# A change to a kernel

A Trainium2 kernel in raw Bass. Each change is traced through the code before it is run; then its result is given, and at the end why.

## The inputs

From the reference program:

~~~python
D_MODEL = 1024
BATCH = 1
SEQ = 512
DEPTH = 1
GRID_W = 64
HEAD_DIM = 64
ATTN_WIDTH = D_MODEL // 2
N_ATTN_HEADS = ATTN_WIDTH // HEAD_DIM
N_KV_HEADS = N_ATTN_HEADS // 4
KV_WIDTH = N_KV_HEADS * HEAD_DIM
SSM_WIDTH = D_MODEL // 2
SSM_HEAD_DIM = 64
SSM_HEADS = SSM_WIDTH // SSM_HEAD_DIM
SSM_GROUPS = 2
SSM_STATE = 128
SSM_CHUNK = 128
CONV_K = 5
XBC_WIDTH = SSM_WIDTH + 2 * SSM_GROUPS * SSM_STATE
D_MIX = ATTN_WIDTH + SSM_WIDTH
IN_SPLITS = (ATTN_WIDTH,
             ATTN_WIDTH + KV_WIDTH,
             ATTN_WIDTH + 2 * KV_WIDTH,
             ATTN_WIDTH + 2 * KV_WIDTH + SSM_WIDTH,
             ATTN_WIDTH + 2 * KV_WIDTH + SSM_WIDTH + XBC_WIDTH)
IN_WIDTH = IN_SPLITS[-1] + 2 * SSM_HEADS
Q_BLOCK = 128
ROPE_THETA = 10000.0
ROPE_AXIS_DIM = HEAD_DIM // 2
N_EXPERTS = 32
TOP_K = 4
D_EXPERT = D_MODEL
SWIGLU_LIMIT = 7.0
SWIGLU_ALPHA = 1.702
MOE_BLOCK = 128
EPS = 1e-6
kernel_name = "hymba_ssd_axial_gqa_moe_encoder"
_drawn_inputs = setup_inputs
def setup_inputs(seed: int = 0) -> dict:
    key = jax.random.key(seed)
    ks = jax.random.split(key, 24)
    f32 = jnp.float32
    nrm = lambda k, shape, s: jax.random.normal(k, shape, f32) * s
    gain = lambda k, shape: 1.0 + 0.02 * jax.random.normal(k, shape, f32)
    dt0 = jnp.exp(jax.random.uniform(ks[7], (DEPTH, 2, SSM_HEADS), f32) * (math.log(0.1) - math.log(0.001)) + math.log(0.001))
    return {
        "x": nrm(ks[0], (BATCH, SEQ, D_MODEL), 1.0),
        "norm_mix": gain(ks[1], (DEPTH, D_MODEL)),
        "w_in": nrm(ks[2], (DEPTH, D_MODEL, IN_WIDTH), D_MODEL ** -0.5),
        "q_norm": gain(ks[3], (DEPTH, HEAD_DIM)),
        "k_norm": gain(ks[4], (DEPTH, HEAD_DIM)),
        "conv_w": nrm(ks[5], (DEPTH, CONV_K, XBC_WIDTH), CONV_K ** -0.5),
        "conv_b": nrm(ks[6], (DEPTH, XBC_WIDTH), 0.02),
        "dt_bias": dt0 + jnp.log(-jnp.expm1(-dt0)),
        "a_log": jnp.log(jax.random.uniform(ks[8], (DEPTH, 2, SSM_HEADS), f32, 1.0, 16.0)),
        "d_skip": gain(ks[9], (DEPTH, SSM_HEADS)),
        "ssm_norm": gain(ks[10], (DEPTH, SSM_WIDTH)),
        "attn_norm": gain(ks[11], (DEPTH, ATTN_WIDTH)),
        "w_out": nrm(ks[12], (DEPTH, D_MIX, D_MODEL), D_MIX ** -0.5),
        "norm_ffn": gain(ks[13], (DEPTH, D_MODEL)),
        "w_router": nrm(ks[14], (DEPTH, D_MODEL, N_EXPERTS), D_MODEL ** -0.5),
        "b_router": nrm(ks[15], (DEPTH, N_EXPERTS), 0.01),
        "w_gate": nrm(ks[16], (DEPTH, N_EXPERTS, D_MODEL, D_EXPERT), D_MODEL ** -0.5),
        "b_gate": nrm(ks[17], (DEPTH, N_EXPERTS, D_EXPERT), 0.01),
        "w_up": nrm(ks[18], (DEPTH, N_EXPERTS, D_MODEL, D_EXPERT), D_MODEL ** -0.5),
        "b_up": nrm(ks[19], (DEPTH, N_EXPERTS, D_EXPERT), 0.01),
        "w_down": nrm(ks[20], (DEPTH, N_EXPERTS, D_EXPERT, D_MODEL), D_EXPERT ** -0.5),
        "b_down": nrm(ks[21], (DEPTH, N_EXPERTS, D_MODEL), 0.01),
    }
def setup_inputs(seed=0):
    import zlib
    import numpy as np
    out = dict(_drawn_inputs(seed))
    spreads = {}
    factors = {'d_skip': 13.317, 'b_router': 2.782, 'b_gate': 8.0, 'b_up': 24.381, 'b_down': 8.0}
    for name, (base, spread) in spreads.items():
        noise = np.random.default_rng([zlib.crc32(name.encode()), seed]).standard_normal(out[name].shape)
        drawn = base * np.exp(spread * noise) if base else spread * noise
        out[name] = __import__('jax').numpy.asarray(drawn.astype(out[name].dtype))
    for name, factor in factors.items():
        out[name] = (out[name] * factor).astype(out[name].dtype)
    return out
~~~

## The kernel

This version passes the check below. Parts that the changes do not touch are left out, as marked.

~~~python
import concourse.bass as bass
from concourse import mybir
from collections import namedtuple
from contextlib import ExitStack
import numpy as np
F32 = mybir.dt.float32
F32R = mybir.dt.float32r
I32 = mybir.dt.int32
U32 = mybir.dt.uint32
ALU = mybir.AluOpType
ACT = mybir.ActivationFunctionType
AX = mybir.AxisListType
P = 128
SEQ, DM = 512, 1024
NT = SEQ // P
KT = DM // P
HD = 64
NH, NKV = 8, 2
SH, SG, SN = 8, 2, 128
HPG = SH // SG
AW = NH * HD
KVW = NKV * HD
SW = SH * HD
GW = SW // SG
# ... lines 25 to 29 left out
INW = DT0 + 2 * SH
CT = XBC // P
NE, TOPK = 32, 4
# ... lines 33 to 40 left out
SLOT = 4096
# ... lines 42 to 49 left out
FIXED = 2
PACE = 2.65
def positions():
    rest, order, work = list(range(FIXED, NE)), list(range(FIXED)), sum(RANK_GROUPS[:FIXED])
# ... lines 54 to 71 left out
VISITS, AT = visits()
NV = len(VISITS)
# ... lines 74 to 106 left out
    return out + [(2, NE - 1, r) for r in range(PIECES)]
TURNING = turning_uses()
# ... lines 109 to 115 stand in the diff
C_GM = C_REP + P
C_EPS = C_GM + MAX_GROUPS
C_ROW = C_EPS + 1
# ... lines 119 to 124 left out
C_TOK = C_KROW + NE
C_FOLD = C_TOK + NT
# ... lines 127 to 129 left out
def constants():
# ... lines 131 to 155 left out
    first = np.maximum(FIXED - row, 0) * f(1 << 15) - row
# ... lines 157 to 161 left out
def units():
# ... lines 163 to 170 left out
    for c in range(NT):
        u += decay_units(c + 1) + [f"yd{c}"] + [f"sf{c}"] * (c < NT - 1) + [f"sb{c}"] * (c > 0)
    for s in range(STEPS):
        if s < NPAIR:
# ... lines 175 to 185 stand in the diff
def decay_units(c):
# ... lines 187 to 196 stand in the diff
    with ctx:
        def sem(name):
            return ctx.enter_context(nc.semaphore(name))
        big = ctx.enter_context(nc.sbuf_tensor("ring", [P, 8 * SLOT], F32))
        ring, rows = big[:, 0:6 * SLOT], big[:, 6 * SLOT:8 * SLOT]
# ... lines 202 to 204 left out
        def take(n):
            at[0] += n
            assert at[0] <= REST, at[0]
            return rest[:, at[0] - n:at[0]]
        def cut(ap, *sizes):
            names = "abcd"[:len(sizes)]
            return ap.rearrange(f"p ({' '.join(names)}) -> p {' '.join(names)}", **dict(zip(names, sizes)))
        const = take(C_END)
        c_le, c_ge, c_gt, c_lt, ident, ones, iota = (const[:, n * P:(n + 1) * P] for n in range(7))
        cos_t = cut(const[:, C_COS:C_SIN], NT, HD)
        sin_t = cut(const[:, C_SIN:C_END], NT, HD)
        eps_c, row_c, tok_c = const[:, C_EPS:C_EPS + 1], const[:, C_ROW:C_ROW + 1], const[:, C_TOK:C_FOLD]
        one_c = ones[:, 0:1]
# ... lines 218 to 222 left out
        dtb, alog, dsk = take(2 * SH), take(2 * SH), take(SH)
# ... lines 224 to 227 left out
        pc_att, pc_ssm, pc_ffn = pcol[:, 56:60], pcol[:, 60:64], pcol[:, 64:72]
        hTm = cut(rows[:, 0:SLOT], KT, SEQ)
# ... lines 230 to 236 left out
        probsT = [cut(xsb_w[:, 2048 + n * 512:2560 + n * 512], NT, P) for n in range(4)]
        xc_w = take(CT * SEQ)
        xc = cut(xc_w, CT, SEQ)
        zs_w = take(NT * SW)
        zs = cut(zs_w, NT, SW)
        vs_w = take(NT * KVW)
        vs = cut(vs_w, NT, KVW)
# ... lines 244 to 250 left out
        xs = cut(xs_w, NT, SW)
# ... lines 252 to 256 left out
        ytmp = [xpad_w[:, n * 512:n * 512 + 512] for n in range(2)]
        QKW = (NH + NKV) * HD
        qk_w = take(3 * QKW + 2 * KVW)
# ... lines 260 to 273 stand in the diff
        nmx = take(NT); ws = cut(take(NT * TOPK), NT, TOPK); wsum = take(NT); wrec = take(NT)
        items_f = cut(take(2 * IW), 2, IW)
        expert_i, over_i = take(NE), take(IW)
# ... lines 277 to 302 left out
        w_in = cut(ring[:, 0:KT * INW], KT, INW)
        x1 = cut(ring[:, SLOT:2 * SLOT], NT, DM)
        prev_w = ring[:, 2 * SLOT:2 * SLOT + 3072]
# ... lines 306 to 320 stand in the diff
        bank = [pair[n // 2][:, n % 2 * 512:n % 2 * 512 + 512] for n in range(8)]
        RINGB = 7
        order = units()
        where = {u: divmod(n, RINGB) for n, u in enumerate(order)}
# ... lines 325 to 327 left out
        def wait_full(eng, u):
            turn, b = where[u]
            eng.wait_ge(psum_full[b], turn + 1)
            return bank[b]
        def freed(ins, u):
            ins.then_inc(psum_free[where[u][1]], 1)
        def wait_taken(eng, u):
            turn, b = where[u]
            eng.wait_ge(psum_free[b], turn + 1)
# ... lines 337 to 343 stand in the diff
        s_conv, s_sgx, s_xc = sem("conv_ready"), sem("conv_sigmoid"), sem("xc_ready")
        s_dta, s_dtl, s_da = sem("dt_abs"), sem("dt_log"), sem("da_ready")
        s_sm, s_g = sem("scaled_mask"), sem("decay_ready")
        s_xdt, s_prev = sem("xdt_ready"), sem("prev_ready")
        s_qss, s_qrs, s_rot = sem("qk_copied"), sem("qk_rstd"), sem("qk_rotated")
        s_qsq = sem("qk_squares")
        s_zsig = sem("z_sigmoid")
# ... lines 351 to 358 stand in the diff
        s_wrg = sem("router_gained")
        s_key, s_prm, s_ovf = sem("keys_compared"), sem("order_columns"), sem("overflow_columns")
# ... lines 361 to 371 left out
        s_sgin, s_sg, s_act_, s_y, s_scat = (sem("gate_clamped"), sem("gate_sigmoid"), sem("act_ready"),
                                             sem("y_ready"), sem("scattered"))
        s_dvo, s_done, s_moves = sem("overflow_chain"), sem("overflow_done"), sem("pool_moves")
        w_in_d = d["w_in"][0].rearrange("(k p) n -> p k n", p=P)
        w_out_d = d["w_out"][0].rearrange("(k p) n -> p k n", p=P)
        x_d = d["x"][0].rearrange("(t p) n -> t p n", p=P)
        out_d = out[0]
        hn_d = hn
# ... lines 380 to 382 left out
        def over(ap, k):
            return ap.unsqueeze(2).to_broadcast([P, ap.shape[1], k])
# ... lines 385 to 389 left out
        BIASES = ("b_gate", "b_up", "b_down")
# ... lines 391 to 395 left out
        scattered = [sum(VISITS[w][1] for w in range(v)) for v in range(NV + 1)]
# ... lines 397 to 476 left out
        def _(sp):
            def load(n, e):
                m, j, r = STREAM[n]
                turn, slot = at_piece[m, j, r]
                if turn:
                    piece_used(sp, n - NRING)
                sp.dma_start(pieces[slot], piece_source(m, e, r)).then_inc(s_raw[slot], 16)
            sp.dma_start(const, d["const"]).then_inc(s_const, 16)
            for t in range(NT):
                sp.dma_start(xsb[:, t, :], x_d[t]).then_inc(s_x[t], 16)
            for name, r0, n in (("norm_mix", 0, 8), ("conv_b", 8, 8), ("conv_w", 16, 40),
                                ("attn_norm", 56, 4), ("ssm_norm", 60, 4), ("norm_ffn", 64, 8)):
                src = d[name][0]
                if name == "conv_w":
                    src = src.rearrange("k (c p) -> (k c) p", p=P)
                else:
                    src = src.rearrange("(c p) -> c p", p=P)
# ... lines 494 to 499 stand in the diff
                                     (dsk, d["d_skip"][0]), (brow, d["b_router"][0]),
# ... lines 501 to 537 stand in the diff
                m, j, r = STREAM[n]
                if j not in held:
                    if j == FIXED:
                        sp.wait_ge(s_tab, 1)
                    held[j] = position_expert(sp, j)
                load(n, held[j])
            sp.wait_ge(s_over, 1)
            def over_loads(q):
                sp.wait_ge(s_done, q + 1)
                e = over_expert(sp, q)
                for m in range(3):
                    src = d[BIASES[m]][0, e]
                    for k in range(NQ):
                        sp.dma_start(bias_x[k * TOK:(k + 1) * TOK, m * QW:(m + 1) * QW],
                                     bc(src[k * QW:(k + 1) * QW], TOK)).then_inc(s_bover, 16)
# ... lines 553 to 558 left out
        def _(pool):
# ... lines 560 to 562 left out
            for c in range(NT):
                for di, mask in enumerate((c_gt, c_lt)):
                    for g in range(SG):
# ... lines 566 to 570 left out
                        nc.gpsimd.tensor_tensor(
                            out=sm[k % 2], in0=times(mask, HPG),
                            in1=over(da[:, c, di * SH + g * HPG:di * SH + (g + 1) * HPG], P),
# ... lines 574 to 583 stand in the diff
            p = nc.gpsimd
            p.tensor_copy(payload[:, :, :, 0], over(tok_c, NE)).then_inc(s_pay, 1)
            pool.wait_ge(s_hst, 16 * NT)
            def gather(vi):
# ... lines 588 to 590 left out
                if not isinstance(vi.n, int):
                    pool.sem_inc(s_moves, 1)
# ... lines 593 to 617 left out
            pool.wait_ge(s_ost, 16 * NT)
            for j in range(NE + 1):
                if j + 2 < NE:
                    for vi in visit_at[j + 2]:
                        gather(vi)
# ... lines 623 to 638 stand in the diff
            def link(ins):
                chain[0] += 1
                ins.then_inc(s_act, 1)
                act.wait_ge(s_act, chain[0])
            def rms(out, ss, n):
                link(nc.scalar.activation(out, ss, ACT.Ln, scale=1.0 / n, bias=eps_c))
                return nc.scalar.activation(out, out, ACT.Exp, scale=-0.5)
# ... lines 646 to 651 left out
            rms(rstd, ssq, DM).then_inc(s_rstd, 1)
# ... lines 653 to 671 left out
            def copy_out(u, dst, n=512):
                ps = wait_full(act, u)
                src = ps[:, 0:n]
                if len(dst.shape) == 3:
                    src = cut(src, dst.shape[1], dst.shape[2])
                freed(nc.scalar.activation(dst, src, ACT.Copy), u)
# ... lines 678 to 723 left out
            copy_out("z1", zs[:, 1, :])
            copy_out("z2", zs[:, 2, :])
            copy_out("z3", zs[:, 3, :])
# ... lines 727 to 741 stand in the diff
                        wait_full(act, f"p{s - 2}b")
                    for h in range(2):
                        ps = wait_full(act, f"s{s}{'ab'[h]}")
                        head = s % 4 * 2 + h
                        freed(nc.scalar.activation(probs[s % 2 * 2 + h], ps[:, :], ACT.Exp, scale=HD ** -0.5,
                                                   bias=nb[s % 2][:, h:h + 1],
                                                   accum_out=sums[:, s // 4 % 2, head:head + 1]), f"s{s}{'ab'[h]}")
                if 1 <= s <= NPAIR:
                    n = s - 1
                    if n >= 2:
# ... lines 752 to 772 stand in the diff
                    if t:
                        wait_full(act, f"lg{t - 1}")
                        act.wait_ge(s_hst, 16 * t)
# ... lines 776 to 781 left out
                    rms(nrs[:, 2, t:t + 1], nss[:, 2, t:t + 1], DM).then_inc(s_x1n, 1)
            act.wait_ge(s_h, NT)
            act.dma_start(hn_d[(NT - 1) * P:NT * P, :], hrw).then_inc(s_hst, 16)
# ... lines 785 to 809 left out
            def weigh(vi):
                wait_unit_taken(act, vi.units[2])
                for g in range(vi.G):
                    y = yrow_b[vi.b][:, g * QW:(g + 1) * QW]
                    ins = nc.scalar.activation(y, y, ACT.Copy, scale=wv[vi.ring][:, g:g + 1])
                ins.then_inc(s_y, 1)
# ... lines 816 to 839 left out
        def _(dve):
            v = nc.vector
            chain = [0]
            def link(ins):
                chain[0] += 1
                ins.then_inc(s_dve, 1)
                dve.wait_ge(s_dve, chain[0])
            def tt(out, a, b, op=ALU.mult):
                return v.tensor_tensor(out=out, in0=a, in1=b, op=op)
# ... lines 849 to 883 left out
            for n, ch in enumerate(CHANNELS):
# ... lines 885 to 888 left out
                for j in range(1, CONV):
                    ins = v.scalar_tensor_tensor(out=acc, in0=xpad[:, n % 2, j:j + SEQ],
# ... lines 891 to 919 left out
            def by_head(ap):
                return cut(ap, SH, HD)
# ... lines 922 to 969 left out
            for c in range(NT):
# ... lines 971 to 997 stand in the diff
                v.tensor_reduce(out=msk[:, t, :], in_=chosen[:, t, :, :].rearrange("p k e -> p e k"), axis=AX.X,
                                op=ALU.add).then_inc(s_cnt, 1)
            def weigh(t):
                dve.wait_ge(s_rte, t + 1)
                link(v.reciprocal(wrec[:, t:t + 1], wsum[:, t:t + 1]))
                link(v.tensor_scalar(out=ws[:, t, :], in0=ws[:, t, :], scalar1=wrec[:, t:t + 1], scalar2=None,
                                     op0=ALU.mult))
                link(tt(weighed[:, t, :, :], chosen[:, t, :, :], over(ws[:, t, :], NE)))
                link(v.tensor_reduce(out=payload[:, t, :, 1], in_=weighed[:, t, :, :].rearrange("p k e -> p e k"),
                                     axis=AX.X, op=ALU.add))
# ... lines 1008 to 1010 left out
            def onehot_tiles(vi, e, tiles):
                c = vi.G * TOK
                buf = cut((onehot_x if vi.off else onehot)[:, 0:NT * c], NT, c)
                for t in tiles:
                    v.tensor_scalar(out=buf[:, t, :], in0=iota[:, 0:c], scalar1=vi.off + 1.0,
                                    scalar2=posm[:, t, bass.ds(e, 1)], op0=ALU.add, op1=ALU.is_equal)
            for s in range(STEPS):
                if s < NPAIR:
                    if s >= 2:
                        wait_taken(dve, f"s{s - 2}b")
                    for h in range(2):
                        ps = wait_full(dve, f"s{s}{'ab'[h]}")
                        ins = v.reduce_max(nb[s % 2][:, h:h + 1], ps[:, :], AX.X)
                    link(ins)
                    v.tensor_scalar(out=nb[s % 2], in0=nb[s % 2], scalar1=-HD ** -0.5, scalar2=None,
                                    op0=ALU.mult).then_inc(s_nb, 1)
                if 1 <= s <= NPAIR:
                    n = s - 1
                    if n >= 2:
# ... lines 1030 to 1080 stand in the diff
                    if t == 0:
# ... lines 1082 to 1089 stand in the diff
                    wait_taken(dve, f"lg{t}")
                    link(v.max(m8[:, t, :], lg[:, t, :]))
                    v.tensor_scalar(out=nmx[:, t:t + 1], in0=m8[:, t, 0:1], scalar1=-1.0, scalar2=None,
                                    op0=ALU.mult).then_inc(s_rt, 1)
# ... lines 1094 to 1272 left out
        def _(pe):
            T = nc.tensor
            def begin(u):
                turn, b = where[u]
                if turn:
                    pe.wait_ge(psum_free[b], turn)
                return bank[b]
            def end(ins, u):
                ins.then_inc(psum_full[where[u][1]], 1)
            def transposes(u, ins_):
                ps = begin(u)
                for n, a in enumerate(ins_):
                    k = a.shape[0]
                    last = T.transpose(ps[:, n * P:n * P + k], a, ident[0:k, 0:k])
                end(last, u)
# ... lines 1288 to 1316 left out
            def project(u, t, a, b, src=None, w=None):
                src, w = (hTm, w_in) if src is None else (src, w)
                ps = begin(u)
                for k in range(KT):
                    last = T.matmul(ps[:, 0:b - a], src[:, k, t * P:(t + 1) * P], w[:, k, a:b],
                                    start=(k == 0), stop=(k == KT - 1))
                end(last, u)
# ... lines 1324 to 1394 left out
            def attend(p):
                i, j = divmod(p, 4)
                if i and j == 0:
# ... lines 1398 to 1410 stand in the diff
                for t in range(NT - 1):
                    for k in range(t + 1):
                        last = T.matmul(ps[:, t * NE:(t + 1) * NE], ones if k < t else c_lt, msk[:, k, :],
                                        start=(k == 0), stop=(k == t))
                end(last, "cue")
            for t in range(NT):
                wait_taken(pe, f"tk{t}")
            for s in range(STEPS):
                if s < NPAIR:
                    i, j = divmod(s, 4)
                    pss = [begin(f"s{s}{h}") for h in "ab"]
                    for h in range(2):
                        r = slice(h * HD, (h + 1) * HD)
                        end(T.matmul(pss[h][:, :], qT[r, j, i * P:(i + 1) * P], kT[r, 2 * j // (NH // NKV), :],
                                     start=True, stop=True), f"s{s}{'ab'[h]}")
                if 1 <= s <= NPAIR:
                    for h in range(2):
# ... lines 1428 to 1437 stand in the diff
                            ps = begin(f"{name}{c}")
                            for g in range(SG):
# ... lines 1440 to 1473 stand in the diff
                    for k in range(KT):
                        if k == KT // 2:
                            wait_taken(pe, f"th{t}b")
# ... lines 1477 to 1629 left out
def kernel(**inputs):
# ... lines 1631 to 1640 left out
    hn = nc.dram_tensor("normed_rows", (SEQ, DM), F32, kind="Internal").ap()
# ... lines 1642 to 1644 left out
~~~

## The check

Each version is built for the chip and then run in the instruction-level simulator with its race detector on. The run must end, and the outputs must be finite and agree with the reference within bounds. A version can fail by a data race, a semaphore race, a deadlock, NaN or inf, wrong values, a read of memory that it has not written, or a refusal by the build. The simulator fills memory that was never written with NaN and refuses most reads of bytes that still belong to an earlier tile.

## Change 1, to the kernel above

~~~diff
--- before.py
+++ after.py
@@ -109,7 +109,7 @@
 UNITS = product_units()
 STREAM = weight_stream()
 SETS = 3
-RING_AT = (0, 1, 16, 4, 5, 14, 15, 6, 7, 8, 9, 12, 13, 2, 3, 10, 11)
+RING_AT = (0, 1, 12, 13, 16, 4, 5, 6, 7, 8, 2, 14, 15, 9, 10, 3, 11)
 OVER_USES = [("d", 0), ("r", 0), ("x", 0), ("x", 1), ("a", 0), ("a", 1)]
 C_LE, C_GE, C_GT, C_LT, C_ID, C_ONE, C_IOTA = (n * P for n in range(7))
 C_REP = 7 * P
@@ -175,11 +175,18 @@
             u += [f"s{s}a", f"s{s}b"]
         if 1 <= s <= NPAIR:
             u += [f"p{s - 1}a", f"p{s - 1}b"]
-        if s % 4 == 3 and s < NPAIR:
-            u += [f"yf{s // 4}"] * (s // 4 > 0) + [f"yb{s // 4}"] * (s // 4 < NT - 1)
-        for first, names in ((TM, ("tm{}a", "tm{}b")), (OP, ("op{}a", "op{}b", "th{}a")), (TH, ("th{}b",)), (LG, ("lg{}",))):
-            if turn_at(s, first) is not None:
-                t = turn_at(s, first)
+        if turn_at(s, RS, 4) is not None:
+            u += [f"rs{turn_at(s, RS, 4)}"]
+        if turn_at(s, TS, 2) is not None:
+            u += [f"ts{turn_at(s, TS, 2)}"]
+        if turn_at(s, YO, 2) is not None:
+            i = turn_at(s, YO, 2)
+            u += [f"yf{i}"] * (i > 0) + [f"yb{i}"] * (i < NT - 1)
+        if turn_at(s, OS, 2) is not None:
+            u += [f"os{turn_at(s, OS, 2)}{h}" for h in "ab"]
+        for first, names in ((OP, ("an{}", "op{}a", "op{}b", "th{}a")), (TH, ("th{}b",)), (LG, ("lg{}",))):
+            if turn_at(s, first, 4) is not None:
+                t = turn_at(s, first, 4)
                 for name in names:
                     u += ["cue"] * (name == "op{}b" and t == NT - 1) + [name.format(t)]
     return u + ["cum", "cnt", "cnc", "rnk", "prm"]
@@ -187,10 +194,11 @@
     return [f"cb{c}"] + [f"sg{c}{d}{g}" for d in "fb" for g in range(SG)] if c < NT else []
 CHANNELS = (6, 7, 4, 5, 0, 1, 2, 3)
 NPAIR = NT * NH // 2
-TM, OP, TH, LG = 7, 8, 9, 10
+YO, TS, OS = 1, 3, 5
+RS, OP, TH, LG = 5, 6, 7, 8
 STEPS = LG + 4 * (NT - 1) + 1
-def turn_at(s, first):
-    t, r = divmod(s - first, 4)
+def turn_at(s, first, every):
+    t, r = divmod(s - first, every)
     return t if r == 0 and 0 <= t < NT else None
 def hybrid_layer(nc, d, out, hn):
     ctx = ExitStack()
@@ -260,14 +268,19 @@
         qk, qk2, qk3 = (qk_w[:, n * QKW:(n + 1) * QKW] for n in range(3))
         dtT = qk2[:, 0:SEQ]
         kd = cut(qk_w[:, 3 * QKW:], NKV, 2, HD)
-        mixa, mixs, junk = (qk_w[:, n * 512:n * 512 + 512] for n in range(3))
+        mixs = [qk_w[:, n * 512:n * 512 + 512] for n in range(2)]
+        junk = qk_w[:, 1024:1536]
+        wr = cut(qk_w[:, 3 * QKW:], KT, NE)
+        mixaT = [cut(xc_w[:, n * 512:n * 512 + 512], NH // 2, P) for n in range(2)]
+        rsT, sqT = (xc_w[:, n * 512:n * 512 + 512] for n in (2, 3))
+        mixsT = [cut(xc_w[:, n * 512:n * 512 + 512], SH // 2, P) for n in (4, 5)]
         ssq = take(NT); rstd = take(NT)
         dt_w = take(4 * NT * 16)
         dtr, dta, dtv, da = (cut(dt_w[:, n * NT * 16:(n + 1) * NT * 16], NT, 16) for n in range(4))
         ex = cut(take(NT * 48), NT, 48)
         qss = take(10); qrs = take(10)
         nb = [take(2) for _ in range(2)]
-        sums = cut(take(2 * NH), 2, NH); rsum = take(NH)
+        sums = cut(take(2 * NH), 2, NH)
         nss = cut(take(3 * 8), 3, 8); nrs = cut(take(3 * 8), 3, 8)
         lg = cut(take(NT * NE), NT, NE)
         m8 = cut(take(NT * 8), NT, 8); ix8 = cut(take(NT * 8), NT, 8); ixf = cut(take(NT * 8), NT, 8)
@@ -306,15 +319,15 @@
         prevf = {c: prev_w[:, (c - 1) * 512:c * 512] for c in (1, 2, 3)}
         prevb = {c: prev_w[:, 1536 + c * 512:2048 + c * 512] for c in (0, 1, 2)}
         ydsb = cut(ring[:, 2 * SLOT + 3072:2 * SLOT + 5120], NT, SW)
-        w_out = cut(ring[:, 13312:21504], KT, DM)
-        ta = ring[:, 21504:23552]
+        w_out_s = cut(ring[:, 7 * 2048:9 * 2048], KT // 2, DM)
+        w_out_a = cut(ring[:, 9 * 2048:11 * 2048], KT // 2, DM)
+        ta = ring[:, 11 * 2048:12 * 2048]
         xn = cut(ta, 2, DM)
         xd = [[w[:, n * 512:n * 512 + 512] for n in range(4)] for w in (ta, rows[:, 0:2048])]
         hrw = ta[:, 0:DM]
         hrT = cut(ta[:, DM:2 * DM], KT, P)
-        sgx = [ring[:, 23552 + n * 512:24064 + n * 512] for n in range(2)]
-        cbm = cut(ring[:, 23552:24064], 2, SG * P)
-        wr = cut(ring[:, 24064:24064 + KT * NE], KT, NE)
+        sgx = [ring[:, KT * INW + n * 512:KT * INW + n * 512 + 512] for n in range(2)]
+        cbm = cut(ytmp[0], 2, SG * P)
         praw = hTm[:, 0, 0:P]
         junkx = qT.rearrange("p a b -> p (a b)")[:, 0:DM]
         pair = [ctx.enter_context(nc.psum_tensor(f"pair{n}", [P, 1024], F32)) for n in range(4)]
@@ -337,7 +350,7 @@
         s_const, s_par, s_rows = sem("const_in"), sem("par_in"), sem("rows_in")
         s_x = [sem(f"x{t}_in") for t in range(NT)]
         s_win = [sem(f"w_in{n}_in") for n in range(3)]
-        s_wout, s_wr, s_gffn = sem("w_out_in"), sem("w_router_in"), sem("gain_ffn_in")
+        s_woa, s_wos, s_wr, s_gffn = sem("w_out_attn_in"), sem("w_out_ssd_in"), sem("w_router_in"), sem("gain_ffn_in")
         s_xr = [sem(f"x{t}_again") for t in range(NT)]
         s_rstd, s_xn, s_pad0 = sem("rstd_ready"), sem("xn_ready"), sem("pads_zeroed")
         s_act, s_dve = sem("act_chain"), sem("dve_chain")
@@ -351,8 +364,9 @@
         s_nb = sem("row_max")
         s_of, s_ofree = sem("attn_full"), sem("attn_taken")
         s_ys, s_yn = sem("ssd_rows"), sem("ssd_rstd")
-        s_an = sem("attn_rstd")
-        s_mixa, s_mixs = sem("mix_attn"), sem("mix_ssd")
+        s_an, s_sq = sem("attn_rstd"), sem("attn_squares")
+        s_rs, s_mixs = sem("sums_inverted"), sem("mix_ssd")
+        s_skip, s_y0, s_zg, s_wog = sem("skip_scaled"), sem("skip_added"), sem("z_gated"), sem("w_out_gained")
         s_x1n, s_h = sem("x1_rstd"), sem("h_ready")
         s_hst, s_ost = sem("h_stored"), sem("x1_stored")
         s_rt, s_rte, s_cnt = sem("logit_max"), sem("weights_exp"), sem("mask_ready")
@@ -494,6 +508,8 @@
                 sp.dma_start(praw[r0:r0 + n, :], src).then_inc(s_par, 16)
             for n, (a, b) in enumerate(((XBC0, INW), (0, Z0), (Z0, XBC0))):
                 sp.dma_start(w_in[:, :, a:b], w_in_d[:, :, a:b]).then_inc(s_win[n], 16)
+                if n == 2:
+                    sp.dma_start(w_out_a, w_out_d[:, 0:KT // 2, :]).then_inc(s_woa, 16)
                 if n == 0:
                     for dst, src in ((dtb, d["dt_bias"][0].rearrange("a h -> (a h)")),
                                      (alog, d["a_log"][0].rearrange("a h -> (a h)")),
@@ -501,37 +517,53 @@
                                      (qk[:, 0:HD], d["q_norm"][0]), (qk[:, HD:2 * HD], d["k_norm"][0])):
                         sp.dma_start(dst, bc(src)).then_inc(s_rows, 16)
             wait_full(sp, f"z{NT - 1}")
+            sp.dma_start(w_out_s, w_out_d[:, KT // 2:KT, :]).then_inc(s_wos, 16)
             for t in range(NT):
                 sp.dma_start(x1[:, t, :], x_d[t]).then_inc(s_xr[t], 16)
-            sp.dma_start(w_out, w_out_d).then_inc(s_wout, 16)
+            wait_full(sp, f"tk{NT - 1}")
             sp.dma_start(wr, d["w_router"][0].rearrange("(k p) n -> p k n", p=P)).then_inc(s_wr, 16)
             load(0, 0)
             load(1, 0)
+            wait_full(sp, f"yd{NT - 1}")
             wait_full(sp, f"sb{NT - 1}")
             sp.dma_start(gffn, bc(d["norm_ffn"][0])).then_inc(s_gffn, 16)
-            for t in range(NT):
-                if t == NT - 1:
-                    sp.wait_ge(s_ys, NT)
-                    wait_full(sp, f"yf{NT - 1}")
-                    for n in (2, 3, 4):
-                        load(n, 0)
-                    wait_full(sp, f"p{NPAIR - 1}b")
-                    load(5, 0)
-                    sp.wait_ge(s_of, NPAIR)
-                    load(6, 0)
+            load(2, 0)
+            load(3, 0)
+            def store(t):
                 wait_taken(sp, f"op{t}a")
                 wait_taken(sp, f"op{t}b")
                 sp.dma_start(out_d[t * P:(t + 1) * P, :], x1[:, t, :]).then_inc(s_ost, 16)
-                if t == NT - 1:
-                    for n in range(7, 13):
-                        load(n, STREAM[n][1])
-                if t < NT - 1:
-                    sp.wait_ge(s_h, t + 1)
-                    sp.dma_start(hn_d[t * P:(t + 1) * P, :], hrw).then_inc(s_hst, 16)
+            def store_normed(t):
+                sp.wait_ge(s_h, t + 1)
+                sp.dma_start(hn_d[t * P:(t + 1) * P, :], hrw).then_inc(s_hst, 16)
+            store(0)
+            store_normed(0)
+            sp.wait_ge(s_y0, NT)
+            load(4, 0)
+            sp.wait_ge(s_ys, NT)
+            wait_full(sp, f"yf{NT - 1}")
+            for n in (5, 6, 7):
+                load(n, 0)
+            store(1)
+            store_normed(1)
+            wait_full(sp, f"os{NT - 1}b")
+            for n in (8, 9):
+                load(n, STREAM[n][1])
+            sp.wait_ge(s_ost, 16 * 2)
+            load(10, STREAM[10][1])
+            store(2)
+            store_normed(2)
+            wait_full(sp, f"p{NPAIR - 1}b")
+            load(11, STREAM[11][1])
+            sp.wait_ge(s_of, NPAIR)
+            load(12, STREAM[12][1])
+            store(NT - 1)
+            for n in (13, 14):
+                load(n, STREAM[n][1])
             sp.wait_ge(s_ost, 16 * NT)
             sp.wait_ge(s_hst, 16 * NT)
             wait_full(sp, f"lg{NT - 1}")
-            for n in (13, 14, 15, 16):
+            for n in (15, 16):
                 load(n, STREAM[n][1])
             held = {}
             for n in range(NRING, len(STREAM)):
@@ -574,10 +606,24 @@
                             op=ALU.mult).then_inc(s_sm, 1)
                         k += 1
             wait_taken(pool, "par")
+            pool.wait_ge(s_woa, 16)
+            for n in range(KT // 2):
+                nc.gpsimd.tensor_tensor(out=w_out_a[:, n, :], in0=w_out_a[:, n, :],
+                                        in1=pc_att[:, n:n + 1].to_broadcast([P, DM]), op=ALU.mult).then_inc(s_wog, 1)
+            pool.wait_ge(s_xdt, NT)
+            for c in range(NT):
+                nc.gpsimd.tensor_tensor(out=cut(xs[:, c, :], SH, HD), in0=cut(xs[:, c, :], SH, HD), in1=over(dsk, HD),
+                                        op=ALU.mult).then_inc(s_skip, 1)
+            for c in range(NT):
+                wait_taken(pool, f"yd{c}")
+                pool.wait_ge(s_skip, c + 1)
+                nc.gpsimd.tensor_tensor(out=ydsb[:, c, :], in0=ydsb[:, c, :], in1=xs[:, c, :], op=ALU.add).then_inc(s_y0, 1)
+                pool.wait_ge(s_zsig, c + 1)
+                nc.gpsimd.tensor_tensor(out=zs[:, c, :], in0=zs[:, c, :], in1=xc[:, c, :], op=ALU.mult).then_inc(s_zg, 1)
             pool.wait_ge(s_wr, 16)
             nc.gpsimd.tensor_tensor(out=wr, in0=wr, in1=over(pc_ffn, NE), op=ALU.mult).then_inc(s_wrg, 1)
             wait_full(pool, f"yf{NT - 1}")
-            pool.wait_ge(s_ys, NT)
+            wait_full(pool, f"os{NT - 1}b")
             nc.gpsimd.memset(xc_w[:, 2 * DM:4 * DM], 0.0).then_inc(s_zero, 1)
             pool.wait_ge(s_zero, 1)
             pool.wait_ge(s_of, NPAIR)
@@ -623,16 +669,16 @@
                 if j:
                     for vi in visit_at[j - 1]:
                         scatter(vi)
-            pool.wait_ge(s_scat, 16 * scattered[NV])
-            pool.sem_inc(s_done, 1)
             pool.wait_ge(s_over, 1)
             def over_rows(q):
                 vi = over_visit(q)
+                pool.wait_ge(s_scat, vi.scattered * 16)
+                pool.sem_inc(s_done, 1)
                 gather(vi)
                 scatter(vi)
                 pool.wait_ge(s_scat, (vi.scattered + MAX_GROUPS) * 16)
-                pool.sem_inc(s_done, 1)
             overflow(pool, over_rows)
+            pool.wait_ge(s_scat, 16 * scattered[NV])
         @block.scalar
         def _(act):
             chain = [0]
@@ -727,15 +773,22 @@
             take_heads(3)
             for c in range(NT):
                 decays(c + 1)
+                if c == NT - 1:
+                    for n in range(NT):
+                        nc.scalar.activation(xc[:, n, :], zs[:, n, :], ACT.Sigmoid).then_inc(s_zsig, 1)
                 copy_out(f"yd{c}", ydsb[:, c, :])
-            for c in range(NT):
-                nc.scalar.activation(xc[:, c, :], zs[:, c, :], ACT.Sigmoid).then_inc(s_zsig, 1)
             def weights(t):
                 act.wait_ge(s_rt, t + 1)
                 nc.scalar.activation(ws[:, t, :], m8[:, t, 0:TOPK], ACT.Exp, bias=nmx[:, t:t + 1],
                                      accum_out=wsum[:, t:t + 1]).then_inc(s_rte, 1)
             nc.scalar.preload_act_table_set(LN_AND_EXP)
             for s in range(STEPS):
+                if turn_at(s, OP, 4) is not None:
+                    i = turn_at(s, OP, 4)
+                    act.wait_ge(s_ofree, i + 1)
+                    if i:
+                        wait_full(act, f"an{i - 1}")
+                    nc.scalar.activation(sqT, mixaT[i % 2].rearrange("p a b -> p (a b)"), ACT.Square).then_inc(s_sq, 1)
                 if s < NPAIR:
                     act.wait_ge(s_nb, s + 1)
                     if s >= 2:
@@ -752,21 +805,25 @@
                         act.wait_ge(s_of, n - 1)
                     ps = wait_full(act, f"p{n}a")
                     freed(nc.scalar.activation(probsT[n % 2 * 2], cut(ps[:, :], NT, P), ACT.Copy), f"p{n}a")
-                if turn_at(s, 5) is not None:
-                    i = turn_at(s, 5)
-                    act.wait_ge(s_ofree, i + 1)
-                    link(nc.scalar.activation(junk, mixa, ACT.Square, accum_out=nss[:, 0, i:i + 1]))
-                    rms(nrs[:, 0, i:i + 1], nss[:, 0, i:i + 1], AW).then_inc(s_an, 1)
-                if turn_at(s, 3) is not None:
-                    i = turn_at(s, 3)
+                if turn_at(s, RS, 4) is not None:
+                    i = turn_at(s, RS, 4)
+                    if i:
+                        act.wait_ge(s_ofree, i)
+                    copy_out(f"rs{i}", rsT)
+                if turn_at(s, YO + 1, 2) is not None:
+                    i = turn_at(s, YO + 1, 2)
                     act.wait_ge(s_ys, i + 1)
                     for g in range(SG):
                         col = i * SG + g
-                        link(nc.scalar.activation(junk[:, 0:GW], mixs[:, g * GW:(g + 1) * GW], ACT.Square,
+                        link(nc.scalar.activation(junk[:, 0:GW], mixs[i % 2][:, g * GW:(g + 1) * GW], ACT.Square,
                                                   accum_out=nss[:, 1, col:col + 1]))
                     rms(nrs[:, 1, i * SG:(i + 1) * SG], nss[:, 1, i * SG:(i + 1) * SG], GW).then_inc(s_yn, 1)
-                if turn_at(s, OP) is not None:
-                    t = turn_at(s, OP)
+                if turn_at(s, OP, 4) is not None:
+                    t = turn_at(s, OP, 4)
+                    ps = wait_full(act, f"an{t}")
+                    freed(nc.scalar.activation(nrs[:, 0, t:t + 1], ps[:, 0:1], ACT.Ln, scale=1.0 / AW, bias=eps_c), f"an{t}")
+                    wait_taken(act, f"an{t}")
+                    nc.scalar.activation(nrs[:, 0, t:t + 1], nrs[:, 0, t:t + 1], ACT.Exp, scale=-0.5).then_inc(s_an, 1)
                     if t == NT - 1:
                         for c in range(t):
                             weights(c)
@@ -971,27 +1028,28 @@
                 if c < NT - 1:
                     chunk(c + 1)
                 states(c)
-            link(tt(by_head(ytmp[0]), by_head(prevb[2]), over(ex[:, 2, 40:48], HD)))
-            link(tt(prevb[1], prevb[1], ytmp[0], ALU.add))
-            link(tt(by_head(ytmp[0]), by_head(prevb[1]), over(ex[:, 1, 40:48], HD)))
-            tt(prevb[0], prevb[0], ytmp[0], ALU.add).then_inc(s_prev, 1)
-            dve.wait_ge(s_prev, 1)
+            def carry_back():
+                link(tt(by_head(ytmp[0]), by_head(prevb[2]), over(ex[:, 2, 40:48], HD)))
+                link(tt(prevb[1], prevb[1], ytmp[0], ALU.add))
+                link(tt(by_head(ytmp[0]), by_head(prevb[1]), over(ex[:, 1, 40:48], HD)))
+                tt(prevb[0], prevb[0], ytmp[0], ALU.add).then_inc(s_prev, 1)
+                dve.wait_ge(s_prev, 1)
             def combine(i):
-                dve.wait_ge(s_zsig, i + 1)
-                link(tt(zs[:, i, :], zs[:, i, :], xc[:, i, :]))
-                link(tt(by_head(ytmp[0]), by_head(xs[:, i, :]), over(dsk, HD)))
-                link(tt(ytmp[0], ytmp[0], ydsb[:, i, :], ALU.add))
+                dve.wait_ge(s_y0, i + 1)
+                total = ydsb[:, i, :]
                 for name, col, has in (("yf", 0, i > 0), ("yb", 8, i < NT - 1)):
                     if has:
                         ps = wait_full(dve, f"{name}{i}")
                         freed(tt(by_head(ytmp[1]), by_head(ps[:, :]), over(ex[:, i, col:col + 8], HD)), f"{name}{i}")
                         wait_taken(dve, f"{name}{i}")
-                        link(tt(ytmp[0], ytmp[0], ytmp[1], ALU.add))
-                if i:
-                    wait_full(dve, f"tm{i - 1}b")
+                        link(tt(ytmp[0], total, ytmp[1], ALU.add))
+                        total = ytmp[0]
+                dve.wait_ge(s_zg, i + 1)
+                if i >= 2:
+                    wait_full(dve, f"ts{i - 2}")
                 else:
                     wait_full(dve, f"tk{NT - 1}")
-                tt(mixs, ytmp[0], zs[:, i, :]).then_inc(s_ys, 1)
+                tt(mixs[i % 2], ytmp[0], zs[:, i, :]).then_inc(s_ys, 1)
             def choose(t):
                 link(v.tensor_copy(ixf[:, t, :], ix8[:, t, :].bitcast(U32)))
                 link(tt(chosen[:, t, :, :], times(iota[:, 0:NE], TOPK), over(ixf[:, t, 0:TOPK], NE), ALU.is_equal))
@@ -1030,51 +1088,64 @@
                         dve.wait_ge(s_of, n - 1)
                     ps = wait_full(dve, f"p{n}b")
                     freed(v.tensor_copy(probsT[n % 2 * 2 + 1], cut(ps[:, :], NT, P)), f"p{n}b")
-                if turn_at(s, 6) is not None:
-                    i = turn_at(s, 6)
-                    dve.wait_ge(s_an, i + 1)
-                    v.tensor_scalar(out=mixa, in0=mixa, scalar1=nrs[:, 0, i:i + 1], scalar2=None,
-                                    op0=ALU.mult).then_inc(s_mixa, 1)
-                if turn_at(s, 5) is not None:
-                    i = turn_at(s, 5)
+                if s == 0:
+                    carry_back()
+                if turn_at(s, RS - 1, 4) is not None:
+                    i = turn_at(s, RS - 1, 4)
                     wait_taken(dve, f"s{4 * i + 3}b")
-                    link(v.reciprocal(rsum, sums[:, i % 2, :]))
+                    if i:
+                        wait_full(dve, f"an{i - 1}")
+                    else:
+                        dve.wait_ge(s_zg, NT)
+                    v.reciprocal(by_head(sqT), over(sums[:, i % 2, :], HD)).then_inc(s_rs, 1)
+                if s == NPAIR:
+                    for c in range(NT - 1):
+                        choose(c)
+                if turn_at(s, RS, 4) is not None:
+                    i = turn_at(s, RS, 4)
+                    wait_taken(dve, f"rs{i}")
                     dve.wait_ge(s_of, 4 * i + 4)
-                    if i:
-                        wait_full(dve, f"tm{i - 1}b")
-                    tt(cut(mixa, NH, HD), cut(bank[7][:, :], NH, HD), over(rsum, HD)).then_inc(s_ofree, 1)
-                if turn_at(s, 3) is not None:
-                    combine(turn_at(s, 3))
-                if turn_at(s, 4) is not None:
-                    i = turn_at(s, 4)
+                    if i >= 2:
+                        wait_full(dve, f"op{i - 2}b")
+                    tt(mixaT[i % 2], cut(bank[7][:, :], NH // 2, P), cut(rsT, NH // 2, P)).then_inc(s_ofree, 1)
+                if turn_at(s, TS, 2) is not None:
+                    i = turn_at(s, TS, 2)
                     dve.wait_ge(s_yn, i + 1)
-                    tt(cut(mixs, SG, GW), cut(mixs, SG, GW), over(nrs[:, 1, i * SG:(i + 1) * SG], GW)
+                    tt(cut(mixs[i % 2], SG, GW), cut(mixs[i % 2], SG, GW), over(nrs[:, 1, i * SG:(i + 1) * SG], GW)
                        ).then_inc(s_mixs, 1)
-                if turn_at(s, TM) is not None:
-                    t = turn_at(s, TM)
-                    for h, gain in enumerate((pc_att, pc_ssm)):
-                        u = f"tm{t}{'ab'[h]}"
+                if turn_at(s, YO, 2) is not None:
+                    combine(turn_at(s, YO, 2))
+                if turn_at(s, TS + 1, 2) is not None:
+                    i = turn_at(s, TS + 1, 2)
+                    ps = wait_full(dve, f"ts{i}")
+                    if i >= 2:
+                        wait_full(dve, f"os{i - 2}b")
+                    freed(tt(mixsT[i % 2], cut(ps[:, :], 4, P), over(pc_ssm, P)), f"ts{i}")
+                if turn_at(s, OS, 2) is not None:
+                    t = turn_at(s, OS, 2)
+                    dve.wait_ge(s_xr[t], 16)
+                    for h in range(2):
+                        u = f"os{t}{'ab'[h]}"
                         ps = wait_full(dve, u)
-                        freed(tt(hTm[:, 4 * h:4 * h + 4, t * P:(t + 1) * P], cut(ps[:, :], 4, P), over(gain, P)), u)
-                if turn_at(s, OP) is not None:
-                    t = turn_at(s, OP)
+                        part = x1[:, t, h * 512:h * 512 + 512]
+                        freed(tt(part, ps[:, :], part, ALU.add), u)
+                if turn_at(s, OP, 4) is not None:
+                    t = turn_at(s, OP, 4)
                     if t == NT - 1:
-                        for c in range(t):
-                            choose(c)
-                        for c in range(t):
-                            weigh(c)
                         ps = wait_full(dve, "cue")
                         freed(place(posm[:, 0:t, :], ps[:, 0:t * NE], msk[:, 0:t, :]), "cue")
                         wait_taken(dve, "cue")
                         onehot_tiles(visit_at[0][0], 0, range(t))
-                    dve.wait_ge(s_xr[t], 16)
+                    dve.wait_ge(s_an, t + 1)
                     for h in range(2):
+                        wait_taken(dve, f"os{t}{'ab'[h]}")
                         u = f"op{t}{'ab'[h]}"
                         ps = wait_full(dve, u)
                         part = x1[:, t, h * 512:h * 512 + 512]
-                        freed(tt(part, ps[:, :], part, ALU.add), u)
-                if turn_at(s, TH) is not None:
-                    t = turn_at(s, TH)
+                        freed(v.scalar_tensor_tensor(out=part, in0=ps[:, :], scalar=nrs[:, 0, t:t + 1], in1=part,
+                                                     op0=ALU.mult, op1=ALU.add), u)
+                if turn_at(s, TH, 4) is not None:
+                    t = turn_at(s, TH, 4)
                     ps = wait_full(dve, f"th{t}b")
                     freed(v.tensor_copy(hrT[:, 4:8, :], cut(ps[:, :], 4, P)), f"th{t}b")
                     dve.wait_ge(s_x1n, t + 1)
@@ -1082,8 +1153,11 @@
                         dve.wait_ge(s_gffn, 16)
                     v.scalar_tensor_tensor(out=hrw, in0=x1[:, t, :], scalar=nrs[:, 2, t:t + 1], in1=gffn,
                                            op0=ALU.mult, op1=ALU.mult).then_inc(s_h, 1)
-                if turn_at(s, LG) is not None:
-                    t = turn_at(s, LG)
+                if turn_at(s, LG, 4) is not None:
+                    t = turn_at(s, LG, 4)
+                    if t == NT - 1:
+                        for c in range(t):
+                            weigh(c)
                     ps = wait_full(dve, f"lg{t}")
                     freed(v.scalar_tensor_tensor(out=lg[:, t, :], in0=ps[:, 0:NE], scalar=nrs[:, 2, t:t + 1], in1=brow,
                                                  op0=ALU.mult, op1=ALU.add), f"lg{t}")
@@ -1398,13 +1472,26 @@
                     pe.wait_ge(s_ofree, i)
                 for h in range(2):
                     wait_taken(pe, f"p{p}{'ab'[h]}")
-                for h in range(2):
-                    head = 2 * j + h
-                    kv = head // (NH // NKV)
-                    for kt in range(NT):
-                        last = T.matmul(bank[7][:, head * HD:(head + 1) * HD], probsT[p % 2 * 2 + h][:, kt, :],
-                                        vs[:, kt, kv * HD:(kv + 1) * HD], start=(kt == 0), stop=(kt == NT - 1))
+                kv = 2 * j // (NH // NKV)
+                for kt in range(NT):
+                    for h in range(2):
+                        last = T.matmul(bank[7][h * HD:(h + 1) * HD, j * P:(j + 1) * P], vs[:, kt, kv * HD:(kv + 1) * HD],
+                                        probsT[p % 2 * 2 + h][:, kt, :], start=(kt == 0), stop=(kt == NT - 1))
                 last.then_inc(s_of, 1)
+            def out_half(u, src, w, h, between=None):
+                ps = begin(u)
+                for k in range(KT // 2):
+                    if between and k in between:
+                        between[k]()
+                    last = T.matmul(ps[:, :], src[:, k, :], w[:, k, h * 512:h * 512 + 512],
+                                    start=(k == 0), stop=(k == KT // 2 - 1))
+                end(last, u)
+            def attn_squares(t):
+                pe.wait_ge(s_sq, t + 1)
+                ps = bank[where[f"an{t}"][1]]
+                for n in range(NH // 2):
+                    last = T.matmul(ps[:, 0:1], sqT[:, n * P:(n + 1) * P], one_c, start=(n == 0), stop=(n == NH // 2 - 1))
+                end(last, f"an{t}")
             def before_last_tile():
                 pe.wait_ge(s_cnt, NT - 1)
                 ps = begin("cue")
@@ -1428,10 +1515,21 @@
                         wait_taken(pe, f"s{s - 1}{'ab'[h]}")
                         transposes(f"p{s - 1}{'ab'[h]}",
                                    [probs[(s - 1) % 2 * 2 + h][:, n * P:(n + 1) * P] for n in range(NT)])
+                if turn_at(s, RS, 4) is not None:
+                    i = turn_at(s, RS, 4)
+                    pe.wait_ge(s_rs, i + 1)
+                    ps = begin(f"rs{i}")
+                    for n in range(NH // 2):
+                        last = T.transpose(ps[:, n * P:(n + 1) * P], sqT[:, n * P:(n + 1) * P], ident)
+                    end(last, f"rs{i}")
                 if 2 <= s <= NPAIR + 1:
                     attend(s - 2)
-                if turn_at(s, 3) is not None:
-                    c = turn_at(s, 3)
+                if turn_at(s, TS, 2) is not None:
+                    i = turn_at(s, TS, 2)
+                    pe.wait_ge(s_mixs, i + 1)
+                    transposes(f"ts{i}", [mixs[i % 2][:, n * P:(n + 1) * P] for n in range(4)])
+                if turn_at(s, YO, 2) is not None:
+                    c = turn_at(s, YO, 2)
                     pe.wait_ge(s_prev, 1)
                     for name, prev, has in (("yf", prevf, c > 0), ("yb", prevb, c < NT - 1)):
                         if has:
@@ -1440,34 +1538,30 @@
                                 last = T.matmul(ps[:, g * GW:(g + 1) * GW], xc[:, 6 + g, c * P:(c + 1) * P],
                                                 prev[c][:, g * GW:(g + 1) * GW], start=True, stop=True)
                             end(last, f"{name}{c}")
-                if turn_at(s, TM) is not None:
-                    t = turn_at(s, TM)
-                    pe.wait_ge(s_mixa, t + 1)
-                    transposes(f"tm{t}a", [mixa[:, n * P:(n + 1) * P] for n in range(4)])
-                    pe.wait_ge(s_mixs, t + 1)
-                    transposes(f"tm{t}b", [mixs[:, n * P:(n + 1) * P] for n in range(4)])
-                if turn_at(s, OP) is not None:
-                    t = turn_at(s, OP)
-                    wait_taken(pe, f"tm{t}a")
-                    wait_taken(pe, f"tm{t}b")
-                    pe.wait_ge(s_wout, 16)
-                    project(f"op{t}a", t, 0, 512, hTm, w_out)
+                if turn_at(s, OS, 2) is not None:
+                    t = turn_at(s, OS, 2)
+                    wait_taken(pe, f"ts{t}")
+                    pe.wait_ge(s_wos, 16)
+                    for h in range(2):
+                        out_half(f"os{t}{'ab'[h]}", mixsT[t % 2], w_out_s, h)
+                if turn_at(s, OP, 4) is not None:
+                    t = turn_at(s, OP, 4)
+                    pe.wait_ge(s_ofree, t + 1)
+                    pe.wait_ge(s_wog, KT // 2)
+                    begin(f"an{t}")
+                    out_half(f"op{t}a", mixaT[t % 2], w_out_a, 0, {2: lambda: attn_squares(t)})
                     if t == NT - 1:
                         before_last_tile()
-                    ps = begin(f"op{t}b")
-                    for k in range(KT):
-                        if k == KT - 2:
-                            wait_taken(pe, f"op{t}a")
-                            transposes(f"th{t}a", [x1[:, t, n * P:(n + 1) * P] for n in range(4)])
-                        last = T.matmul(ps[:, :], hTm[:, k, t * P:(t + 1) * P], w_out[:, k, 512:DM],
-                                        start=(k == 0), stop=(k == KT - 1))
-                    end(last, f"op{t}b")
-                if turn_at(s, TH) is not None:
-                    t = turn_at(s, TH)
+                    def first_rows():
+                        wait_taken(pe, f"op{t}a")
+                        transposes(f"th{t}a", [x1[:, t, n * P:(n + 1) * P] for n in range(4)])
+                    out_half(f"op{t}b", mixaT[t % 2], w_out_a, 1, {3: first_rows})
+                if turn_at(s, TH, 4) is not None:
+                    t = turn_at(s, TH, 4)
                     wait_taken(pe, f"op{t}b")
                     transposes(f"th{t}b", [x1[:, t, n * P:(n + 1) * P] for n in range(4, 8)])
-                if turn_at(s, LG) is not None:
-                    t = turn_at(s, LG)
+                if turn_at(s, LG, 4) is not None:
+                    t = turn_at(s, LG, 4)
                     wait_taken(pe, f"th{t}a")
                     pe.wait_ge(s_wrg, 1)
                     ps = begin(f"lg{t}")
~~~

### Trace

1. The diff, in order.
- `RING_AT`: new order of the 17 weight pieces.
- `units()`, `turn_at`, step constants: `tm` goes; `rs`, `ts`, `os` and `an` are new. `YO,TS,OS = 1,3,5` every 2 steps; `RS,OP,TH,LG = 5,6,7,8` every 4.
- Buffers: two `mixs`; `wr` over `kd`; `mixaT`, `rsT`, `sqT`, `mixsT` in `xc_w`; `w_out_s`, `w_out_a`, `ta`, `sgx`, `cbm` moved.
- Semaphores: `s_wout`, `s_mixa` go; `s_woa`, `s_wos`, `s_sq`, `s_rs`, `s_skip`, `s_y0`, `s_zg`, `s_wog` arrive.
- SP: `w_out_a` loads right after the third `w_in` part; the other loads are interleaved with stores.
- Pool: gains `w_out_a`, scales `xs`, adds it to `ydsb`, gates `zs`; overflow waits altered.
- ACT: sigmoids before `yd3`, `sqT` squares, `rsT` copy, `an` norm.
- DVE: `carry_back`, new combine, reciprocals, `mixaT`, `mixsT`, two adds into `x1`, `choose` at `s == NPAIR`.
- PE: transposed attention output in bank 7, `rs`, `ts`, `os`, `an`, split `op`.

2. Unit order. NPAIR = 4*8//2 = 16 and STEPS = 8+12+1 = 21. At s=5, `units()` gives s5a, s5b, p4a, p4b, rs0, ts1, yf2, yb2, os0a, os0b. PE at s=5 issues the same names in the same order, with `attend(3)` on bank 7 between. At s=18 (t=3) the list is an3, op3a, cue, op3b, th3a. PE begins an3, then op3a, then cue, then op3b, and th3a inside op3b. The orders agree, so turns on the seven banks stay aligned.

3. Attention output. `bank[7][h * HD:(h + 1) * HD, j * P:(j + 1) * P]` opens two groups at once in one bank. Does the second `start` destroy the first group? h=0 writes partitions 0-63 and h=1 writes 64-127. The Trainium skill's PSUM page puts the cleared bits per bank and per written 32-partition quadrant, so the groups are independent. A later j clears bits only, and the finished data stay. kv = 2j//4 gives 0,0,1,1, right for both heads.

4. Normalising. `sqT[q, head*64+d]` = 1/sum. Transposing block n gives, at partition p, the value for head 2n + p//64, matching the layout of bank 7. `rs0` at s=5 waits `s_rs >= 1`, which DVE posts at s=4 after s3b is taken. DVE then multiplies one PSUM and one SBUF operand, which is legal, and `s_ofree` reaches 1 before `attend(4)` at s=6. The algebra holds. The attention gain is on w_out_a's rows, and the rstd is per query in `scalar=nrs[:, 0, t:t + 1]`.

5. Where do the moved ring buffers lie? The ring is 6*4096 = 24576 columns.
- INW = 512+128+128+512+1024+16 = 2320, so `w_in = cut(ring[:, 0:KT * INW], KT, INW)` occupies 0..18559.
- `w_out_s` is 7*2048..9*2048 = 14336..18431.
- `w_out_a` is 9*2048..11*2048 = 18432..22527.
- `ta` is 22528..24575.
- `sgx` is 18560..19583.

So `w_out_a` shares 18432..18559 with `w_in`. Block k=7 starts at 7*2320 = 16240, so these are its columns 2192..2319: the last 112 XBC channels and the 16 dt columns. `w_out_a` also contains all of both `sgx` buffers.

6. Is the `w_out_a` load ordered after those users? SP runs
`for n, (a, b) in enumerate(((XBC0, INW), (0, Z0), (Z0, XBC0)))`, with `sp.dma_start(w_in[:, :, a:b], ...)` each trip. At n=0 the range is 1280..2319, which writes ring 17520..18559 of block 7. Trip n=1 writes columns 0..767 and n=2 writes 768..1279. Then, still in trip 2, comes `sp.dma_start(w_out_a, w_out_d[:, 0:KT // 2, :]).then_inc(s_woa, 16)`. Nothing in the loop waits on `s_win[0]`, and the printed first wait is `wait_full(sp, f"z{NT - 1}")`, after the loop. The removed `w_out` load stood behind exactly that wait; the new one does not.

7. Could the common queue order the two writes? The Trainium skill's DMA page says two DMAs through the same engine and queue are not ordered in their writes, and that only the completion semaphore orders them. The first `w_in` DMA and the `w_out_a` DMA therefore write 128 shared columns with no order: a write-write race. PE reads of `w_in[:, 7, ...]` for XBC and dt wait at most for a `w_in` load, and no later wait by SP holds the `w_out_a` write behind them. That is a second race. ACT's conv sigmoid into `sgx` is a third, since SP waits for no convolution before overwriting 18560..19583.

8. Could Pool's gain wait save this? `wait_taken(pool, "par")` and `pool.wait_ge(s_woa, 16)` hold only the Pool multiplication, after the DMA has landed. They leave the DMA itself unordered. The multiplication also writes inside `w_in` and `sgx`, with no wait on the conv in the printed lines.

9. `w_out_s` at 14336 overlaps `w_in` too, but it is issued after `wait_full(sp, "z3")`. It starts above `ydsb`'s end, 13312. Whether z3 is the last read of `w_in` depends on PE lines left out. The old `w_out` load at 13312 used the same wait.

10. `choose`. DVE has `if s == NPAIR: for c in range(NT - 1): choose(c)`, so at s=16 it handles c = 0, 1, 2. `lg` runs at s = 8, 12, 16, 20, so tile 2's logits are also made at s=16, in the LG block further down the same DVE step. `choose(2)` reads `ix8[:, 2, :]` before `lg[:, 2, :]` and `m8[:, 2, :]` exist. The line writing `ix8` is left out, but it cannot precede the logits usefully. The old `choose` stood at s=20 against lg2 at s=18. At that point `ix8[:, 2, :]` still holds the NaN fill, and the check fails a version for a read of memory that it has not written. This is a second fault, met much later.

11. Remaining places. `mixs[i % 2]` at i=2 waits ts0 full, and `mixsT` at i=2 waits os0b full. `mixaT[i % 2]` at i=2 waits op0b full. `sqT` squares for i wait `s_ofree >= i+1`, which follows the `rs` transposes. The next reciprocal waits an{i-1}. `x1` receives `os` before `op` by `wait_taken(dve, "os..")`. Pool's memset of the `mixsT` area waits os3b. These close. The aliases of `chosen`, `msk` and `payload` are left out.

12. Weighing. The first fault met is at the start of the run: two DMAs write ring columns 18432..18559 with no semaphore between them, followed by unordered accesses to `w_in` and `sgx`. It exists on every schedule. The early `choose(2)` would read indices before they exist, but only near step 16. The forecast is a data race reported over the `w_out_a` load.

Verdict before the run: it fails with a data race (chance of passing: 4 in 100).

### Result

The version failed with a data race.

~~~text
RaceCondition: Single-core race (core 0)
WRITE(ring) without proper synchronization with prior op WRITE(ring) that updates w_in0_in to 16, but this WRITE only waited on w_in0_in >= 0. Both are SDMA packets (numbered per (queue, engine) ring, over the whole run, in the order their producers registered them): prior is packets on HWDGE queue of SP (qSPDynamicHW) engines 0,1,2,3,4,5,6,7,8,9,10,11,12,13,14,15 (#11 on engine 0); current is packets on HWDGE queue of SP (qSPDynamicHW) engines 0,1,2,3,4,5,6,7,8,9,10,11,12,13,14,15 (#20 on engine 0): same ring (engine 0), but no packet from #11 up to (not including) #20 carries DMB or WB, and  [cut]
Prior Instruction I-63 :  SP DMACopy out=[dt.float32@ring_set+1280:[[32768, 128], [2320, 8], [1, 1040]]] in=[dt.float32@in_w_in_set+1280:[[2320, 128], [296960, 8], [1, 1040]]] queue=qSPDynamicHW mode=Copy oob_is_err=True cce_op=AluOpType.bypass single_packet=False ant_dge_precooked=True  update:S[w_in0_in]+=16
Current Instruction I-72 :  SP DMACopy out=[dt.float32@ring_set+18432:[[32768, 128], [1024, 4], [1, 1024]]] in=[dt.float32@in_w_out_set:[[1024, 128], [131072, 4], [1, 1024]]] queue=qSPDynamicHW mode=Copy oob_is_err=True cce_op=AluOpType.bypass single_packet=False ant_dge_precooked=True  update:S[w_out_attn_in]+=16
~~~

## Trying a fix

Steps 5 to 7 found this: prior I-63 is the first `w_in` load, signalling `w_in0_in`, and current I-72 is the `w_out_a` load at `ring_set+18432`; the message is cut after "and". The load must follow the last `w_in` and `sgx` users. Step 10's early `choose(2)` is mended too.

~~~diff
--- before.py
+++ after.py
@@ -509,6 +509,4 @@
             for n, (a, b) in enumerate(((XBC0, INW), (0, Z0), (Z0, XBC0))):
                 sp.dma_start(w_in[:, :, a:b], w_in_d[:, :, a:b]).then_inc(s_win[n], 16)
-                if n == 2:
-                    sp.dma_start(w_out_a, w_out_d[:, 0:KT // 2, :]).then_inc(s_woa, 16)
                 if n == 0:
                     for dst, src in ((dtb, d["dt_bias"][0].rearrange("a h -> (a h)")),
@@ -518,4 +516,5 @@
                         sp.dma_start(dst, bc(src)).then_inc(s_rows, 16)
             wait_full(sp, f"z{NT - 1}")
+            sp.dma_start(w_out_a, w_out_d[:, 0:KT // 2, :]).then_inc(s_woa, 16)
             sp.dma_start(w_out_s, w_out_d[:, KT // 2:KT, :]).then_inc(s_wos, 16)
             for t in range(NT):
@@ -1099,5 +1098,5 @@
                         dve.wait_ge(s_zg, NT)
                     v.reciprocal(by_head(sqT), over(sums[:, i % 2, :], HD)).then_inc(s_rs, 1)
-                if s == NPAIR:
+                if s == NPAIR + 1:
                     for c in range(NT - 1):
                         choose(c)
~~~

Behind `wait_full(sp, f"z{NT - 1}")` the old `w_out` load already covered the tail of `w_in`, and the old `wr` load covered `sgx[1]`, so both should be free. `choose` at step 17 follows tile 2's logits at 16 and precedes `cue` at 18. Pool waits longer for `s_woa`, but z3 likely needs nothing later from Pool. Left-out aliases, such as the early sigmoids over `xc` and `cbm` over `ytmp[0]`, remain the main risk. Chance of passing: 57 in 100.

The patched version deadlocked.

~~~text
DeadlockException: Deadlock detected!
simulate(): machine quiescent with 24 timeline(s) still parked — deadlock:
  core 0 I-1793: parked on SemWait { wait: SyncWait { sync_type: semaphore, id: 100, ant_name: Some("psum_full0"), wait_mode: sem_ge_imm, wait_value: Some(19), wait_reg: None }, receive_overhead_ns: 8 }
  core 0 I-2673: parked on SemWait { wait: SyncWait { sync_type: semaphore, id: 103, ant_name: Some("psum_full3"), wait_mode: sem_ge_imm, wait_value: Some(17), wait_reg: None }, receive_overhead_ns: 8 }
  core 0 I-2675: parked on DeviceAcquire { device: Engine { engine: Activation, component: WAIT_STAGE }, role: OTHER, parts: DeviceParts { mask: 65535, mode: 0 } }
  core 0 I-2677: parked on DeviceAcquire { device: Engine { engine: Activation, component: WAIT_STAGE }, role: OTHER, parts: DeviceParts { mask: 65535, mode: 0 } }
[cut]
~~~

### A second try, on top of the first

The race is gone and a deadlock that it hid shows; neither first-try line makes it. The message, cut, parks one timeline on `psum_full3` at 19-free 17 and I-1793 on `psum_full0` at 19. Those are units 115 and 126, eleven apart. `p5a` and `yf3` are eleven apart in `units()`, so likely ACT waits for `p5a` in step 6 and Pool or SP for `yf3`. With `RINGB = 7`, `p5a` reuses the bank of `ts1`: between them stand yf2, yb2, os0a, os0b, s6a, s6b. PE's `begin` waits for `ts1` taken, but DVE takes it in step 6 only after `wait_full(dve, f"p{n}b")`, and `p5b` follows `p5a` on PE. The change's `TS + 1` block stands too late. `p7a` and `ts2` repeat this in step 8. DVE must take `ts` before waiting for `p`, which moving the block supplies.

~~~diff
--- before.py
+++ after.py
@@ -1082,4 +1082,10 @@
                     v.tensor_scalar(out=nb[s % 2], in0=nb[s % 2], scalar1=-HD ** -0.5, scalar2=None,
                                     op0=ALU.mult).then_inc(s_nb, 1)
+                if turn_at(s, TS + 1, 2) is not None:
+                    i = turn_at(s, TS + 1, 2)
+                    ps = wait_full(dve, f"ts{i}")
+                    if i >= 2:
+                        wait_full(dve, f"os{i - 2}b")
+                    freed(tt(mixsT[i % 2], cut(ps[:, :], 4, P), over(pc_ssm, P)), f"ts{i}")
                 if 1 <= s <= NPAIR:
                     n = s - 1
@@ -1115,10 +1121,4 @@
                 if turn_at(s, YO, 2) is not None:
                     combine(turn_at(s, YO, 2))
-                if turn_at(s, TS + 1, 2) is not None:
-                    i = turn_at(s, TS + 1, 2)
-                    ps = wait_full(dve, f"ts{i}")
-                    if i >= 2:
-                        wait_full(dve, f"os{i - 2}b")
-                    freed(tt(mixsT[i % 2], cut(ps[:, :], 4, P), over(pc_ssm, P)), f"ts{i}")
                 if turn_at(s, OS, 2) is not None:
                     t = turn_at(s, OS, 2)
~~~

Each `ts` is issued by PE one step earlier, and `mixsT` reuse waits for `os0b` or `os1b`, issued at least three steps before, so the moved block waits for nothing later. Walking all printed step units seven back finds no other such ring, with `p5a` and `p7a` the only two that close one. Left-out lines and races in the later steps, which no run has reached yet, remain the risk. Chance of passing: 66 in 100.

The patched version passed the check.

The run confirms that the three repairs together pass; none was tested alone, and the patched version was not run on a chip. The load wait cures the race but gives up the `w_out_a` load's early start during the projections. The second cause's "at 19-free 17" should read 17. The first forecast's "covered `sgx[1]`" is true only of its first 256 columns. The "likely" in the first try rests on left-out lines. The one in the second rests on the cut message and on a count of units whose first names are left out; the ring from `ts1` to `p5a` itself can be counted in the printed code.

## Why change 1 failed

The rule that decides the race is in the Trainium skill's DMA page: writes of DMAs on one engine and queue are not ordered by it, and the page has the issuing engine wait on the first DMA's completion semaphore; a wait on work that itself waited for it serves too. Before the change, `w_out` overlapped `w_in` too, but was loaded after `wait_full(sp, f"z{NT - 1}")`.

A chip could be harmed too: either write may land last, so `w_out` weights could stand in the last XBC and the dt columns of `w_in`, or `w_in` weights in `w_out_a`.

The second fault was a deadlock. With seven banks in turn, a unit cannot begin until the unit seven places earlier is taken. An engine that must take the earlier one must therefore not first wait for the later one, or for anything that PE issues after it. Matching unit order on both sides does not ensure this.

For `choose`, the rule is plain program order: a tile's logits must precede the reading of its indices.

The trace in hindsight. The forecast was right. Steps 5 to 7 decided it.

Step 2 showed that `units()` and PE name the units in one order, but nothing checked the order in which DVE takes them against the banks' reuse. Step 11's "These close" covers data reuse and not that. The race hid the deadlock until the first try.

Some claims rested on left-out lines: the PE reads and the ACT sigmoid in step 7, "no wait on the conv" for Pool in step 8, and in step 10 the line that writes `ix8` and the effect of its NaN fill. Step 9 left open whether z3 ends the reads of `w_in`; the patched version passes with both `w_out` loads behind that wait.

The early `choose(2)` of step 10 is moved to step 17 in the patched version. Its effect was not seen in a run: the first failed on the race, and the move was in place in both later ones.

To carry over. When a load is hoisted ahead of the wait it used to follow and its buffer is moved, compute the column ranges of everything still live there, and look for a wait, direct or through another engine, on the last use by each engine and on the completion of each earlier DMA that writes there, since sharing a queue does not order their writes. When units are added to a bank ring, also check for each unit that the one whose bank it reuses is taken before its taker waits for anything later.
